# A change to a kernel

A Trainium2 kernel in raw Bass. Each change is traced through the code before it is run; then its result is given, and at the end why.

## The inputs

From the reference program:

~~~python
D_MODEL = 1024
BATCH = 1
SEQ = 256
DEPTH = 1
GLA_HEADS = 4
GLA_DK = D_MODEL // 2
GLA_DV = D_MODEL
GLA_GATE_RANK = 16
GLA_TAU = 16.0
GLA_CHUNK = 64
DSA_HEADS = 8
DSA_HEAD_DIM = 128
DSA_LATENT = 256
IDX_HEADS = 8
IDX_DIM = 64
DSA_TOPK = 256
Q_BLOCK = 128
PEER_HEADS = 8
PEER_NKEYS = 128
PEER_NEXPERTS = PEER_NKEYS * PEER_NKEYS
PEER_DKEY = 256
PEER_TOPK = 16
PEER_TOKEN_BLOCK = 128
NORM_EPS = 1e-6
IN_SIZES = (GLA_DK, GLA_DK, GLA_DV, GLA_DV, GLA_GATE_RANK,
            DSA_HEADS * DSA_HEAD_DIM, DSA_LATENT, IDX_HEADS * IDX_DIM, IDX_DIM, IDX_HEADS,
            D_MODEL, D_MODEL)
IN_TOTAL = sum(IN_SIZES)
PLE_DIM = 256
D_CONF = D_MODEL // 2
D_SC = D_MODEL // 2
N_GROUPS_CONF = 8
N_GROUPS_SC = 8
CONF_KERNEL = 31
SC_KERNEL = 3
FFN_KERNEL = 3
D_FF = 2816
EPS = 1e-6
W_IN_COLS = 2 * D_CONF + 3 * D_SC + 2 * D_MODEL
_drawn_inputs = setup_inputs
def setup_inputs(seed=0):
    out = dict(first_inputs(seed))
    for name, value in second_inputs(seed + 1).items():
        if name != "x":
            out[name + "_2"] = value
    return out
def setup_inputs(seed=0):
    import zlib
    import numpy as np
    out = dict(_drawn_inputs(seed))
    spreads = {}
    factors = {'gla_b_gate': 7.207,
     'gla_norm_g': 3.852,
     'dsa_kv_norm_g': 3.141,
     'b_gate_2': 8.0,
     'conv_a_b_2': 4.56,
     'ln_a_g_2': 3.478,
     'ln_a_b_2': 8.0,
     'conv_f_b_2': 6.11,
     'g_ple_2': 24.142}
    for name, (base, spread) in spreads.items():
        noise = np.random.default_rng([zlib.crc32(name.encode()), seed]).standard_normal(out[name].shape)
        drawn = base * np.exp(spread * noise) if base else spread * noise
        out[name] = __import__('jax').numpy.asarray(drawn.astype(out[name].dtype))
    for name, factor in factors.items():
        out[name] = (out[name] * factor).astype(out[name].dtype)
    return out
~~~

## The kernel

This version passes the check below. Parts that the changes do not touch are left out, as marked.

~~~python
from contextlib import ExitStack
import concourse.bass as bass
from concourse import mybir
F32 = mybir.dt.float32
U32 = mybir.dt.uint32
F32R = mybir.dt.float32r
ALU = mybir.AluOpType
ACT = mybir.ActivationFunctionType
X = mybir.AxisListType.X
P = 128
T = 256
NT = T // P
# ... lines 13 to 47 left out
def work_table():
# ... lines 49 to 52 left out
    def block(key, engine, c=None):
# ... lines 54 to 87 left out
    for j in range(11):
        chunk(("up", j), "up_w", KD, j, 512)
        for b in range(4):
            block(("up", 4 * j + b), "V")
# ... lines 92 to 113 left out
    at, last, before = [], {}, []
# ... lines 115 to 128 left out
HALVES = [("n1", KD), ("ba", 1), ("bb", 1), ("wo", KD), ("n2", KD), ("z", KD), ("o", KD), ("up", KD), ("pg", KD)]
# ... lines 130 to 143 left out
def two_blocks(nc, w, out):
    with ExitStack() as ctx:
# ... lines 146 to 152 left out
        ps = ctx.enter_context(nc.psum_tensor("ps", [P, 8, 512], F32))
        BK = [ps[:, b, :] for b in range(8)]
# ... lines 155 to 160 left out
        ident, ones = sb("ident", [P, P]), sb("ones", [P, P])
# ... lines 162 to 164 left out
        xT = sb("xT", [P, KD, T])
        with ExitStack() as over:
            x2_lo = over.enter_context(nc.sbuf_tensor("x2_lo", [P, KD, T + 2], F32R))
        sq = sb("sq", [P, KD, T])
# ... lines 169 to 258 left out
        wuk = sq[:, :, :]
# ... lines 260 to 321 left out
        pleT = sq[:, 6:8, :]
# ... lines 323 to 355 left out
        def _(sp):
# ... lines 357 to 387 left out
            sp.dma_start(xT[:, :, :], w["x_t"]).then_inc(S("x_in"), 16)
# ... lines 389 to 420 left out
        def _(pool):
# ... lines 422 to 432 left out
            pool.memset(ones[:, :], 1.0)
            pool.memset(epsc[:, 1:2], EPS * EPS)
            link(pool.memset(epsc[:, 0:1], EPS), "ones")
# ... lines 436 to 448 left out
                                        base=t * P, pattern=[[-1, nk]], channel_multiplier=1), "causal")
                pool.wait_ge(S("picked"), t + 1)
                link(pool.affine_select(out=madd[:, t, 0:nk], in_=madd[:, t, 0:nk], compare_op=ALU.is_ge, fill=OUT_OF,
                                        base=t * P, pattern=[[-1, nk]], channel_multiplier=1), "madd_ready")
            pool.wait_ge(S("attn_cp"), 1)
            link(pool.affine_select(out=attn[:, :, :], in_=attn[:, :, :], compare_op=ALU.is_ge, fill=0.0, base=0,
                                    pattern=[[0, 2 * GH], [1, P]], channel_multiplier=-1), "attn_ready")
            def gather(j, even, landed=None):
                pool.indirect_dma_start(out=rows[j], out_offset=None, in_=w["experts"],
                                        in_offset=bass.IndirectOffsetOnAxis(ap=rowid[:, even, j:j + 1], axis=0)
                                        ).then_inc(S(landed or f"rows_in{j // 2}"), 16)
            def first_head():
                pool.wait_ge(S("rows_ready"), 1)
                for j in range(EK):
                    if j == 8:
                        pool.wait_ge(S("h2tok"), 4)
                    if j >= 9:
                        b = 9 + (j - 8) // 2 * 2
                        pool.wait_ge(S("product"), BLOCK_AT[("pq", b)] + 1)
                    gather(j, 0)
            def head(g, even, last=False):
                pool.wait_ge(S("rows_ready"), g + 1)
                pool.sem_inc(S("tick"), 1)
                for p in range(PAIRS):
                    pool.wait_ge(S("v_used"), (g - 1) * EK + 2 * p + 2)
                    pool.sem_inc(S("tick"), 1)
                    for j in (2 * p, 2 * p + 1):
                        gather(j, even, "last_row" if last and j == LAST_J else None)
            first_head()
            with pool.Fori(1, N_HEAD - 1, 2) as g:
                head(g, 1)
                head(g + 1, 0)
            head(N_HEAD - 1, 1, last=True)
        @block.tensor
        def _(pe):
            done = [0]
            def begin(key):
                n = BLOCK_AT[key]
                assert n == done[0], (key, n, done[0])
                done[0] += 1
                c = chunk_of(n)
                if key[0] == "down":
                    pass
                elif c in PARTED:
                    pe.wait_ge(S("w_lo"), split_count(c, 0 if c == FIRST_C else KD - 1))
                else:
                    pe.wait_ge(*arrival(c))
                if BANK_BEFORE[n] is not None:
                    e = BLOCKS[BANK_BEFORE[n]][1]
                    pe.wait_ge(S("taken_" + e), taken_by(e, BANK_BEFORE[n]))
                if c in PARTED:
                    return BK[BANK_OF[n]], None
                _, _, kt, _, _, nn = CHUNKS[c]
                whole = raw[:, (c - FIRST_C) % SLOTS, 0:kt * nn]
                return BK[BANK_OF[n]], whole.rearrange("p (k n) -> p k n", n=nn)
            def product(key, rhs, c0, m=P, kt=KD, ready=None):
                bank, wt = begin(key)
                for k in range(kt):
                    if ready:
                        pe.wait_ge(S(ready), k + 1)
                    mm = pe.matmul(bank[0:m, 0:T], wt[:, k, c0:c0 + m], rhs[:, k, :], start=k == 0, stop=k == kt - 1)
                mm.then_inc(S("product"), 1)
            def three(out, key, c0, k, x_hi, x_lo, m=P):
                c = chunk_of(BLOCK_AT[key])
                hi, lo = (by_block(a, CHUNKS[c][5]) for a in parts(c)[1:])
                pe.matmul(out, hi[:, k, c0:c0 + m], x_hi[:, k, :], start=k == 0, stop=False, skip_group_check=True)
                pe.matmul(out, lo[:, k, c0:c0 + m], x_hi[:, k, :], start=False, stop=False, skip_group_check=True)
                return pe.matmul(out, hi[:, k, c0:c0 + m], x_lo[:, k, :], start=False, stop=k == KD - 1,
                                 skip_group_check=True)
            def column(key):
                return key[1] * P % CHUNKS[chunk_of(BLOCK_AT[key])][5]
            def abreast(name, m, x_hi, x_lo, stage, between=None, after=KD - 2, n=T):
                outs = [begin((name, b))[0][:, 0:n] for b in range(m)]
                for k in range(KD):
                    pe.wait_ge(S("x_lo"), halves(stage, k))
                    if name == "z" and k in (2, 4, 6):
                        pe.wait_ge(S("w_lo"), split_count(FIRST_C, k))
                    for b in range(m):
                        mm = three(outs[b], (name, b), column((name, b)), k, x_hi, x_lo)
                        if k == KD - 1:
                            mm.then_inc(S("product"), 1)
                    if between and k == after:
                        between()
            def product_parted(key, x_hi, x_lo, c0=None, m=P, n=T, between=None):
                bank, _ = begin(key)
                for k in range(KD):
                    mm = three(bank[0:m, 0:n], key, column(key) if c0 is None else c0, k, x_hi, x_lo, m)
                    if between and k == 3:
                        between()
                mm.then_inc(S("product"), 1)
            def product_tok(key, t, c0, n):
                bank, _ = begin(key)
                c = chunk_of(BLOCK_AT[key])
                hi, lo = (by_block(a, CHUNKS[c][5])[:, :, c0:c0 + n] for a in parts(c)[1:])
                for k in range(KD):
                    x_hi, x_lo = n_hi[:, k, t * P:(t + 1) * P], n_lo[:, k, t * P:(t + 1) * P]
                    pe.matmul(bank[:, 0:n], x_hi, hi[:, k, :], start=k == 0, stop=False, skip_group_check=True)
                    pe.matmul(bank[:, 0:n], x_hi, lo[:, k, :], start=False, stop=False, skip_group_check=True)
                    mm = pe.matmul(bank[:, 0:n], x_lo, hi[:, k, :], start=False, stop=k == KD - 1, skip_group_check=True)
                mm.then_inc(S("product"), 1)
            def products(name, rhs, c0, kt=KD, ready=None):
                for b in range(8):
                    product((name, b), rhs, c0(b), kt=kt, ready=ready if b == 0 else None)
            def sum_block(tag, k):
                pe.wait_ge(S(tag + "_sq"), k + 1)
                pe.matmul(BK[4][:, 0:T], ones[:, :], sq[:, k, :], start=k == 0, stop=k == KD - 1,
                          skip_group_check=True).then_inc(S(tag + "_ss"), 1)
            def sum_all(ready, summed, n, src, bank, at=1):
                pe.wait_ge(S(ready), at)
                for k in range(n):
                    mm = pe.matmul(BK[bank][:, 0:T], ones[:, :], src[:, k, :], start=k == 0, stop=k == n - 1)
                mm.then_inc(S(summed), 1)
            def norm2_sums():
                pe.wait_ge(S("n2_sum"), KD - 2)
                pe.wait_ge(S("n2_sq"), KD)
                two = (0, KD - 1)
                for k in two:
                    pe.matmul(BK[4][:, 0:T], ones[:, :], hT[:, k, :], start=k == 0, stop=k == KD - 1,
                              skip_group_check=True)
                for t in range(NT):
                    for k in two:
                        mm = pe.matmul(BK[5][:, t:t + 1], hT[:, k, t * P:(t + 1) * P], ones[:, 0:1],
                                       start=k == 0, stop=k == KD - 1, skip_group_check=True)
                mm.then_inc(S("norm_ss"), 1)
            pe.wait_ge(S("ones"), 1)
            pe.wait_ge(S("c_in"), 16)
            for i in range(2):
                mm = pe.matmul(BK[i], ones[0:1, :], c_all[0:1, i * 512:(i + 1) * 512], start=True, stop=True)
            mm.then_inc(S("c_mm"), 1)
            for k in range(KD):
                sum_block("n1", k)
            pe.wait_ge(S("ada_dot"), 10)
            for k in range(KD):
                pe.matmul(BK[7][:, 0:T], ones[:, :], sq[:, k, :], start=True, stop=True)
            abreast("iq", 2, n_hi, n_lo, "n1")
            for b in range(2, 4):
                product_parted(("iq", b), n_hi, n_lo)
            product_parted(("ik", 0), n_hi, n_lo, c0=0)
            product_parted(("low", 0), n_hi, n_lo, c0=128, m=32 + IH)
            def index(i):
                t, h = i // IH, i % IH
                if i == 0:
                    pe.wait_ge(S("pool_consts"), 1)
                    pe.wait_ge(S("taken_A"), taken_by("A", BLOCK_AT[("ik", 0)]))
                if i >= 2:
                    pe.wait_ge(S("rel"), i - 1)
                pe.matmul(BK[4 + i % 2][:, 0:P * (t + 1)], iqT[:, h // 2, t * P:(t + 1) * P],
                          ikT[:, h % 2, 0:P * (t + 1)], start=True, stop=True).then_inc(S("index_mm"), 1)
            def plain(name, b):
                product_parted((name, b), n_hi, n_lo)
            for b in range(2):
                index(2 * b)
                index(2 * b + 1)
                plain("kv", b)
                if b == 0:
                    pe.wait_ge(S("taken_A"), taken_by("A", BLOCK_AT[("low", 0)]))
                    for t in range(NT):
                        mm = pe.transpose(BK[7][:, t * IH:(t + 1) * IH], low[32:32 + IH, t * P:(t + 1) * P],
                                          ident[32:32 + IH, 32:32 + IH])
                    mm.then_inc(S("iw_mm"), 1)
            for b in range(6):
                index(4 + 2 * b)
                index(5 + 2 * b)
                plain("dq", b)
                if b == 3:
                    sum_all("kv_sq", "norm_ss", 2, pr, 6)
# ... lines 615 to 716 left out
            for h in range(AH):
# ... lines 718 to 722 left out
                if h == 0:
                    pe.wait_ge(S("o_sq"), GH)
                    for i in range(GH):
                        for b in range(2):
                            mm = pe.matmul(BK[6 + i // 2][:, (i % 2) * T:(i % 2 + 1) * T], ones[:, :], gT[:, 2 * i + b, :],
# ... lines 728 to 780 left out
                    turn_h2(1)
                if b == 5:
                    pe.wait_ge(S("h2tok"), 2)
                    turn_h2(2)
                    turn_h2(3)
            head_scores(7)
            def turn_experts(t):
                for b in range(2):
                    pe.wait_ge(S("experts"), 2 * t + b + 1)
                    for k in range(4 * b, 4 * b + 4):
                        mm = pe.transpose(BK[2 * t + b][:, (k % 4) * P:(k % 4 + 1) * P],
                                          pacc[:, t, k * P:(k + 1) * P], ident[:, :])
                    mm.then_inc(S("expert_mm"), 1)
            def head(g, t, first=False, last=False):
                for p in range(PAIRS):
                    alone = last and p >= PAIRS - 2
                    if not alone:
                        pe.wait_ge(S("diag"), g * EK + 2 * p + 2)
                    for j in (2 * p, 2 * p + 1):
                        if alone and t == NT - 1 and j == LAST_J:
                            break
                        if alone:
                            pe.wait_ge(S("diag"), g * EK + j + 1)
                        for b in range(2):
                            mm = pe.matmul(BK[4 + 2 * t + b], diag[:, j, :], rows[j][:, D + b * 512:D + (b + 1) * 512],
                                           start=first and j == 0,
                                           stop=last and j == (LAST_J - 1 if t == NT - 1 else LAST_J), skip_group_check=True)
                        mm.then_inc(S("v_used"), 1)
            pe.wait_ge(S("scores"), NT * EH)
            head(0, 0, first=True)
            with pe.Fori(1, EH - 1, 1) as g:
                head(g, 0)
            head(EH - 1, 0, last=True)
            head(EH, 1, first=True)
            with pe.Fori(EH + 1, N_HEAD - 1, 1) as g:
                head(g, 1)
            turn_experts(0)
            head(N_HEAD - 1, 1, last=True)
            turn_experts(1)
            abreast("z", 4, h_hi, h_lo, "z")
            pe.wait_ge(S("nm_sq"), 2 * KD)
            for k in range(KD):
                mm = pe.matmul(BK[3][:, 0:T], g2e[:, k:k + 1].broadcast_to([P, P]), sq[:, k, :],
                               start=k == 0, stop=k == KD - 1)
            mm.then_inc(S("nm_ss"), 1)
            for b in range(4, 28):
                product_parted(("z", b), h_hi, h_lo)
                if b == 11:
                    pe.wait_ge(S("nm_added"), 1)
                    for k in range(2):
                        mm = pe.matmul(BK[2][:, T:2 * T], ones[:, :], sq[:, k, :], start=k == 0, stop=k == 1)
                    mm.then_inc(S("nm_ss"), 1)
                if b == 19:
                    pe.wait_ge(S("nm_root"), 1)
                    pe.wait_ge(S("vec_conv"), 2)
                    pe.wait_ge(S("act_conv"), CC + 2 * PE_TAPS)
                    for i in range(2):
                        for n in range(PE_TAPS):
                            tap = CK - PE_TAPS + n
                            mm = pe.matmul(BK[2 + i][:, 0:T], tap_diag[:, i * PE_TAPS + n, :],
                                           apad[:, 2 + i, tap:tap + T], start=n == 0, stop=n == PE_TAPS - 1)
                        mm.then_inc(S("conv_mm"), 1)
            pe.wait_ge(S("vec_conv"), 4)
            products("yb", sT, lambda b: b * P, kt=CC)
            for b in range(28, 34):
                product_parted(("z", b), h_hi, h_lo)
            sum_all("conv_a", "conv_mm", CC, acc, 3, at=CONV_STEPS)
            for b in range(34, 36):
                product_parted(("z", b), h_hi, h_lo)
            sum_all("ln_sq", "conv_mm", CC, agate, 3)
            pe.wait_ge(S("p_in"), 16)
            for b in range(8):
                product(("pl", b), pleT, b * P, kt=2)
            products("ya", acc, lambda b: b * P, kt=CC, ready="branch_a")
            abreast("o", 4, c_hi, c_lo, "o")
            for b in range(4, 8):
                product_parted(("o", b), c_hi, c_lo)
            def sum_two(tag):
                pe.wait_ge(S(tag + "_added"), 1)
                for k in range(2):
                    mm = pe.matmul(BK[2][:, 0:T], ones[:, :], sq[:, k, :], start=k == 0, stop=k == 1)
                mm.then_inc(S("norm_ss"), 1)
            abreast("up", 4, h_hi, h_lo, "up", between=lambda: sum_two("nff"))
            for b in range(4, 2 * FB):
                product_parted(("up", b), h_hi, h_lo)
            for j in range(4):
                outs = [begin(("down", 2 * j + b))[0] for b in range(2)]
                for half in range(2):
                    c = CHUNK_AT[("down", j, half)]
                    pe.wait_ge(S("w_lo"), split_count(c))
                    hi, lo = (by_block(a, 256) for a in parts(c)[1:])
                    for b in range(2):
                        o, cs = outs[b][:, 0:T], slice(b * P, (b + 1) * P)
                        for k in range(FB // 2):
                            f = half * FB // 2 + k
                            if j == 0 and b == 0:
                                pe.wait_ge(S("f_lo"), f + 1)
                            pe.matmul(o, hi[:, k, cs], f_hi[:, f, :], start=f == 0, stop=False, skip_group_check=True)
                            pe.matmul(o, lo[:, k, cs], f_hi[:, f, :], start=False, stop=False, skip_group_check=True)
                            mm = pe.matmul(o, hi[:, k, cs], f_lo(f), start=False, stop=f == FB - 1,
                                           skip_group_check=True)
                        if half:
                            mm.then_inc(S("product"), 1)
                    if half == 0:
                        mm.then_inc(S("down_half"), 1)
            def turn_out(k):
                pe.wait_ge(S("x5g"), k + 1)
                for t in range(NT):
                    mm = pe.transpose(BK[2 * t + k // 4][:, (k % 4) * P:(k % 4 + 1) * P],
                                      x5g[:, k, t * P:(t + 1) * P], ident[:, :])
                mm.then_inc(S("out_mm"), 1)
            abreast("pg", 4, h_hi, h_lo, "pg", between=lambda: sum_two("np"), after=4)
            for b in range(4, 8):
                product_parted(("pg", b), h_hi, h_lo)
                if b == 4:
                    pe.wait_ge(S("late_root"), 2)
                if b >= 6:
                    turn_out(2 * b - 12)
                    turn_out(2 * b - 11)
            for k in range(4, 7):
                turn_out(k)
            pe.wait_ge(S("taken_V"), taken_by("V", BLOCK_AT[("pg", 5)]))
            pe.wait_ge(S("nl_sum"), 4)
            for k in (0, 5, 6, 7):
                if k == KD - 1:
                    turn_out(k)
                pe.wait_ge(S("nl_sq"), k + 1)
                for t in range(NT):
                    mm = pe.matmul(BK[4 + t][:, 0:1], sq[:, k, t * P:(t + 1) * P], ones[:, 0:1],
                                   start=k == 0, stop=k == KD - 1, skip_group_check=True)
            mm.then_inc(S("norm_ss"), 1)
        @block.scalar
        def _(act):
            n_of = {}
            def link(ins, name="act_step"):
                n_of[name] = n_of.get(name, 0) + 1
                ins.then_inc(S(name), 1)
                act.wait_ge(S(name), n_of[name])
            taken = [0]
            def take(key, out, func=ACT.Copy, m=slice(0, P), n=T, **kw):
                b = BLOCK_AT[key]
                assert BLOCKS[b][1] == "A" and taken_by("A", b) == taken[0] + 1, key
                taken[0] += 1
                act.wait_ge(S("product"), b + 1)
                act.activation(out, BK[BANK_OF[b]][m, 0:n], func, **kw).then_inc(S("taken_A"), 1)
            parted = [0]
            def part():
                n = parted[0]
                parted[0] += 1
                c = PARTED[n]
                whole, hi, _ = parts(c)
                act.wait_ge(*arrival(c))
                if 3 <= n < PARTED_EARLY:
                    act.wait_ge(S("product"), last_product(PARTED[n - 3]) + 1)
                if PARTED_EARLY < n < PARTED_EARLY + SLOTS:
                    act.wait_ge(S("v_used"), (N_HEAD - 1) * EK + 13 + n - PARTED_EARLY)
                act.activation(hi, whole, ACT.Copy).then_inc(S("w_hi"), 1)
            def part_first():
                assert parted[0] == PARTED_EARLY
                parted[0] += 1
                whole, hi, _ = parts(FIRST_C)
                act.wait_ge(S("v_used"), (N_HEAD - 1) * EK + 8)
                for q in range(4):
                    act.wait_ge(*arrival_first(q))
                    act.activation(quarter(hi, q), quarter(whole, q), ACT.Copy).then_inc(S("w_hi"), 1)
            def hi_of_x(k, gain):
                act.activation(h_hi[:, k, :], xT[:, k, :], ACT.Copy, scale=gain).then_inc(S("x_hi"), 1)
# ... lines 948 to 959 left out
            for k in range(KD):
                act.activation(sq[:, k, :], xT[:, k, :], ACT.Square).then_inc(S("n1_sq"), 1)
            act.wait_ge(S("ones"), 1)
# ... lines 963 to 1030 left out
            link(act.activation(cum, cum, ACT.Ln, bias=ones[:, 0:1]), "gate_ln")
# ... lines 1032 to 1142 left out
            for k in range(KD):
# ... lines 1144 to 1146 left out
                act.activation(x2_hi[:, k, 0:T], xT[:, k, :], ACT.Copy, scale=mod[:, k:k + 1]).then_inc(S("x_hi"), 1)
                act.activation(hT[:, k, :], xT[:, k, :], ACT.Square).then_inc(S("n2_sq"), 1)
# ... lines 1149 to 1239 left out
            def squares(t, k):
                cs = slice(t * P, (t + 1) * P)
                act.wait_ge(S("expert_x"), KD * t + k + 1)
                act.activation(sq[:, k, cs], xT[:, k, cs], ACT.Square).then_inc(S("nm_sq"), 1)
# ... lines 1244 to 1322 left out
            def after_residual(key, tag, gain, k):
                act.wait_ge(S("taken_V"), taken_by("V", BLOCK_AT[(key, k)]))
                hi_of_x(k, gain)
                act.activation(sq[:, k, :], xT[:, k, :], ACT.Square).then_inc(S(tag + "_sq"), 1)
# ... lines 1327 to 1335 left out
            def part_f(b):
                act.wait_ge(S("taken_V"), taken_by("V", BLOCK_AT[("up", 4 * (b // 2) + 2 + b % 2)]))
# ... lines 1338 to 1367 left out
            def ready_out(k):
                act.wait_ge(S("x5"), k + 1)
                act.activation(sq[:, k, :], xT[:, k, :], ACT.Square).then_inc(S("nl_sq"), 1)
                if k < KD - 1:
                    act.activation(x5g[:, k, :], xT[:, k, :], ACT.Copy, scale=col("g_final_2", k)).then_inc(S("x5g"), 1)
# ... lines 1373 to 1387 left out
        def _(v):
# ... lines 1389 to 1424 left out
            v.tensor_tensor(hT[:, :, :], xT[:, :, :], stat[:, 1:2, :].broadcast_to([P, KD, T]), ALU.mult
# ... lines 1426 to 1625 left out
            def add_to_first(tag, k, a=sq):
# ... lines 1627 to 1630 left out
            def lo_of_x2(k):
# ... lines 1632 to 1636 left out
                stt(x2_lo[:, k, 0:T], xT[:, k, :], mod[:, k:k + 1], x2_hi[:, k, 0:T].bitcast(F32), ALU.mult, ALU.subtract
                    ).then_inc(S("x_lo"), 1)
            rest()
            for b in range(8):
                if b in (2, 4, 6):
                    rest()
                link(stt(xT[:, b, :], arrived(("wo", b))[:, 0:T], adaT[:, 16 + b:17 + b], xT[:, b, :], ALU.mult, ALU.add),
# ... lines 1644 to 1651 left out
            for k in range(KD):
                stt(hT[:, k, :], xT[:, k, :], mod[:, k:k + 1], stat[:, 1, :]).then_inc(S("n2_scaled"), 1)
# ... lines 1654 to 1786 left out
            def lo_of_x(stage, k, gain):
                v.wait_ge(S("x_hi"), halves(stage, k))
                stt(h_lo[:, k, :], xT[:, k, :], gain, h_hi[:, k, :].bitcast(F32), ALU.mult, ALU.subtract
# ... lines 1790 to 1796 left out
            def gather_squares(tag, ready, i):
                v.wait_ge(S(ready), 2 * i + 2)
                ins = v.tensor_tensor(sq[:, 0:2, :], sq[:, 0:2, :], sq[:, 2 * i:2 * i + 2, :], ALU.add)
# ... lines 1800 to 1806 left out
            def expert_x(t, k):
                v.wait_ge(S("expert_mm"), 2 * t + k // 4 + 1)
                cs = slice(t * P, (t + 1) * P)
                stt(xT[:, k, cs], BK[2 * t + k // 4][:, (k % 4) * P:(k % 4 + 1) * P], adaT[:, 40 + k:41 + k],
                    xT[:, k, cs], ALU.mult, ALU.add).then_inc(S("expert_x"), 1)
# ... lines 1812 to 1874 left out
            for half in range(2):
# ... lines 1876 to 1882 left out
                if half == 0:
                    v.wait_ge(S("nm_ss"), 1)
                    add_squares("nm", sq, "nm_sq", KD)
# ... lines 1886 to 1952 left out
            for k in range(KD):
                if k == 4:
                    rest()
                ins = stt(xT[:, k, :], xT[:, k, :], col("final_norm_g", k), stat[:, 0, :])
            link(ins)
            rest()
            def residual(key, k):
                link(v.tensor_tensor(xT[:, k, :], arrived((key, k))[:, 0:T], xT[:, k, :], ALU.add), "taken_V")
            for k in range(KD):
                residual("o", k)
                if k:
                    lo_of_x("up", k - 1, col("g_ffn_2", k - 1))
                if k == 5:
                    gather_squares("nff", "nff_sq", 1)
            lo_of_x("up", 7, col("g_ffn_2", 7))
# ... lines 1968 to 1972 left out
            def gates(i):
                for b in (2 * i, 2 * i + 1):
                    scaled(("up", 4 * i + b % 2), upad[:, b % 4, 2:])
# ... lines 1976 to 1987 left out
            def values(i):
# ... lines 1989 to 1991 left out
                for b in (2 * i, 2 * i + 1):
                    ins = v.tensor_tensor(fT(b), arrived(("up", 4 * i + 2 + b % 2))[:, 0:T], gelu2[:, b % 4, :],
# ... lines 1994 to 2032 left out
            def gated_ple(b):
                v.wait_ge(S("gate_p"), b + 1)
                link(v.tensor_tensor(gelu2[:, b % 4, :], gelu2[:, b % 4, :], ple[:, b, :], ALU.mult))
                link(v.tensor_tensor(xT[:, b, :], xT[:, b, :], gelu2[:, b % 4, :], ALU.add), "x5")
# ... lines 2037 to 2044 left out
            v.tensor_scalar(x5g[:, KD - 1, :], xT[:, KD - 1, :], col("g_final_2", KD - 1), None, ALU.mult
# ... lines 2046 to 2051 left out
def layouts(inputs, np):
# ... lines 2053 to 2083 left out
    z, up, down = row("w_in_2"), row("w_up_2"), row("w_down_2")
# ... lines 2085 to 2089 left out
    return {"early_w": early, "ada_w": np.ascontiguousarray(ada_w), "vectors": vectors,
# ... lines 2091 to 2093 left out
            "o_w": even(row("w_o_2"), 512), "up_w": chunks(up, *pairs),
# ... lines 2095 to 2113 left out
~~~

## The check

Each version is built for the chip and then run in the instruction-level simulator with its race detector on. The run must end, and the outputs must be finite and agree with the reference within bounds. A version can fail by a data race, a semaphore race, a deadlock, NaN or inf, wrong values, a read of memory that it has not written, or a refusal by the build. The simulator fills memory that was never written with NaN and refuses most reads of bytes that still belong to an earlier tile.

## Change 1, to the kernel above

~~~diff
--- before.py
+++ after.py
@@ -861,6 +861,8 @@
                     mm = pe.matmul(BK[2][:, 0:T], ones[:, :], sq[:, k, :], start=k == 0, stop=k == 1)
                 mm.then_inc(S("norm_ss"), 1)
             abreast("up", 4, h_hi, h_lo, "up", between=lambda: sum_two("nff"))
+            for k in range(2):
+                pe.matmul(BK[2][:, T:2 * T], ones[:, :], sq[:, k, :], start=k == 0, stop=k == 1)
             for b in range(4, 2 * FB):
                 product_parted(("up", b), h_hi, h_lo)
             for j in range(4):
~~~

### Trace

1. The diff has one hunk, on the tensor queue. After `abreast("up", 4, ...)` and before `product_parted(("up", 4), ...)` it adds two matmuls: k = 0 and k = 1, output `BK[2][:, T:2 * T]` (columns 256 to 511 of bank 2, all partitions), stationary `ones`, moving `sq[:, 0:2, :]`. It adds no wait and no increment, and the result has no printed reader at this point.

2. Are the operands legal? `ones` is [128, 128] F32, `sq[:, k, :]` is [128, 256] F32, and the output is 256 fp32 values, or 1 KiB inside one 2 KiB bank. The same shape is issued at `b == 11` under `nm_ss`. The group opens with `start=k == 0` and closes with `stop=k == 1`. Legality closes.

3. Is `sq[:, 0:2, :]` written and settled? In `abreast`, `after=KD - 2` is 6, so `sum_two("nff")` runs after k = 6. It executes `pe.wait_ge(S("nff_added"), 1)` and reads the same two slices. The new reads follow on the same queue, so whatever that wait orders before them remains ordered. The data is squares accumulated by `gather_squares`, so nothing unwritten is read.

4. Could a later writer of `sq[:, 0:2, :]` collide with the new reads? The next printed user is `after_residual`, which waits on `taken_V` for its block before writing `sq`. For a block after `up`, that take waits for a `product` increment issued behind the added matmuls, and the Trainium skill says matmuls start and complete in program order. That printed path closes. Any scratch use of `sq` in the left-out lines after `norm_ss` cannot be judged.

5. Does the new group damage the first sum? `sum_two` writes `BK[2][:, 0:T]`, columns 0 to 255, with `stop=k == 1`, then performs `mm.then_inc(S("norm_ss"), 1)`. The added `start=True` clears written-bits over the whole bank but leaves the bytes of columns 0 to 255 alone. The first group is already complete and receives no further accumulation. The value survives, so arithmetic does not fail here.

6. Does an open group of `up` 0 to 3 sit in bank 2? Those groups are open across `between`, where `sum_two` already issues `start` into bank 2, and they end at k = 7 before the addition. The bank table is left out, but no `up` 0 to 3 accumulation continues after the new start. Closed for accumulation.

7. Is the reader of the `nff` sum finished before bank 2 is written again? After `norm_ss` rises, another engine must read `BK[2][:, 0:T]`, since the sum has no other way out of PSUM. The reader's own line is left out. On the tensor queue the sequence is: k = 6 matmuls, wait `nff_added`, two sum matmuls with `norm_ss`, wait `x_lo` for k = 7, twelve matmuls of `three` over four blocks, then the two additions.

8. Does the k = 7 wait order that reader? It is `pe.wait_ge(S("x_lo"), halves(stage, k))`. Its producer is `lo_of_x("up", 7, ...)`, which needs `x_hi` and the residual, not the normalization root. Nothing printed makes that half depend on consuming the `nff` sum. The twelve matmuls take time, but elapsed time is no synchronization edge. No `late_root` wait precedes the addition; the one printed is `pe.wait_ge(S("late_root"), 2)` in the `pg` loop, much later.

9. Do disjoint columns save the pair? The Trainium skill's PSUM page says a tensor write and a scalar or vector read in the same bank and quadrant collide even at disjoint columns. Both accesses cover all four quadrants of bank 2. By contrast, the convolution at `b == 19` waits for `nm_root` before writing bank 3 columns 0 to 255, after the first `nm` sum used them. The added pair lacks any comparable edge, so a bank conflict is open.

10. Can the addition block progress or upset a count? It increments neither `norm_ss` nor `product`; `done` and every later threshold are unchanged. Later `sum_two("np")` reopens bank 2 on the same queue. Deadlock and semaphore faults close.

11. The leading fault is the unordered access to bank 2: the new write against the reader released by `norm_ss`. Byte ranges are disjoint and the reader may finish during the twelve matmuls, so a pass remains possible. A race report based on bank ordering is the likelier forecast; wrong values rank below it.

Verdict before the run: it fails with a data race (chance of passing: 40 in 100).

### Result

The version failed with a data race.

~~~text
PsumBankConflict: PSUM bank conflict (core 0): Activation READ(ps) and the earlier PE WRITE(ps) both use PSUM bank 2, partitions 0-31, and nothing orders them: the earlier instruction is PE instruction #4428 and engine Activation is only synchronized with PE instructions through #4414.
Prior Instruction I-5343 :  PE Matmult out=[dt.float32@ps_set+1280:[[4096, 128], [1, 256]]] in=[dt.float32@sq_set+256:[[2048, 128], [1, 256]], dt.float32@ones_set:[[128, 128], [1, 128]]] start_tensor_calc=False stop_tensor_calc=True tile_size=(128, 128) tile_position=(0, 0) 
Current Instruction I-8899 : ACT Activation wait:S[norm_ss]>=3 out=[dt.float32@stat_set+256:[[512, 128], [1, 256]]] in=[dt.float32@ps_set+1024:[[4096, 128], [1, 256]], dt.float32@epsc_set:[[2, 128], [1, 1]], 0.0009765625, 0] func=ActivationFunctionType.Sqrt  update:S[late_root]++1
~~~

## Trying a fix

Steps 7 to 9 found it. The message names Activation's Sqrt read of bank 2 (`ps_set+1024`), which waits `norm_ss` >= 3, against the added k = 1 write (`ps_set+1280`), PE #4428; ordering reaches only #4414. The Sqrt increments `late_root`, so PE must wait for that first increment before reopening the bank.

~~~diff
--- before.py
+++ after.py
@@ -862,4 +862,5 @@
                 mm.then_inc(S("norm_ss"), 1)
             abreast("up", 4, h_hi, h_lo, "up", between=lambda: sum_two("nff"))
+            pe.wait_ge(S("late_root"), 1)
             for k in range(2):
                 pe.matmul(BK[2][:, T:2 * T], ones[:, :], sq[:, k, :], start=k == 0, stop=k == 1)
~~~

The Sqrt raises `late_root` on completion, so the new wait puts both added writes after its bank read. The count 1 fits the printed wait for 2 after the `np` sum. The wait follows the products of `up` 0 to 3, so a deadlock needs left-out Activation work before the Sqrt that depends on `up` 4 or later, which is unlikely. A left-out early increment of `late_root`, or scratch use of `sq`, is the remaining risk. Chance of passing: 90 in 100.

The patched version passed the check.

The run confirms that the wait for `late_root` at 1 orders the Sqrt's read before both added writes, and that no deadlock or second fault follows in the check; the patched version was not run on a chip. It cures the fault and keeps both matmuls. It gives up the overlap of the added matmuls, and of what follows them on the tensor queue, with that read. That no earlier increment of `late_root` lets the wait pass too soon was inferred before the run, since those lines are left out; the pass bears it out, because the check would otherwise have reported the same pair.

## Why change 1 failed

The deciding rule is the Trainium skill's: two engines on one PSUM bank and quadrant must be ordered, even at disjoint columns. Before the change, no tensor write to bank 2 stood directly behind the signalled sum; what ordered the later writers, likely the bank waits in `begin`, rests on left-out tables. On a chip an overlap would raise `PSUM_COLLISION`, and the read would mostly return wrong data; whether the timing overlaps was not run.

The trace in hindsight. The forecast was right, and by the right cause. Steps 7 to 9 decided it. Step 7 inferred the reader, whose line was left out; the message supplies it. Step 6 closed without the left-out bank table, since the `up` groups end before the addition. Step 4 left scratch use of `sq` open: the patched version shows no fault there with the wait in place, which does not settle it for the version without the wait. The alternative in step 11, that the reader may finish in time, gives no pass, since the message objects to the missing order itself.

To carry over. When a matmul is added after a sum has been signalled to another engine, check that something makes the tensor queue wait for that engine's read of the same PSUM bank and quadrant, even if the columns differ.
